# A change to a kernel

A Trainium2 kernel in Tile for eight cores. Each change is traced through the code before it is run; then its result is given, and at the end why.

## The inputs

From the reference program:

~~~python
D_MODEL = 1024
BATCH = 1
SEQ = 256
DEPTH = 2
HEAD_DIM = 64
D_MIX = D_MODEL
N_HEADS_TOTAL = D_MIX // HEAD_DIM
N_HEADS_DIL = N_HEADS_TOTAL // 2
N_LRU_BLOCKS = N_HEADS_TOTAL // 4
N_HEADS_SB = N_HEADS_TOTAL // 4
W_DIL = N_HEADS_DIL * HEAD_DIM
W_LRU = N_LRU_BLOCKS * HEAD_DIM
W_SB = N_HEADS_SB * HEAD_DIM
D_IN = 4 * W_DIL + 2 * W_LRU + 4 * W_SB
ROPE_DIM = HEAD_DIM // 4
ROPE_THETA = 500000.0
DILATED_PATTERNS = ((128, 1), (512, 4), (2048, 16))
CONV_WIDTH = 4
LRU_C = 8.0
Q_BLOCK = 128
EPS = 1e-6
kernel_name = 'hybrid_dilated_rglru_stickbreaking'
_drawn_inputs = setup_float32
def setup_float32(seed: int = 0) -> dict:
    key = jax.random.key(0)
    ks = jax.random.split(key, 13)
    f32 = jnp.float32
    x = jax.random.normal(ks[0], (BATCH, SEQ, D_MODEL), f32)
    norm_gain = 1.0 + 0.02 * jax.random.normal(ks[1], (DEPTH, D_MODEL), f32)
    w_in = jax.random.normal(ks[2], (DEPTH, D_MODEL, D_IN), f32) * D_MODEL ** -0.5
    conv_w = jax.random.normal(ks[3], (DEPTH, CONV_WIDTH, W_LRU), f32) * CONV_WIDTH ** -0.5
    conv_b = 0.01 * jax.random.normal(ks[4], (DEPTH, W_LRU), f32)
    gate_a_w = jax.random.normal(ks[5], (DEPTH, N_LRU_BLOCKS, HEAD_DIM, HEAD_DIM), f32) * HEAD_DIM ** -0.5
    gate_a_b = 0.01 * jax.random.normal(ks[6], (DEPTH, N_LRU_BLOCKS, HEAD_DIM), f32)
    gate_x_w = jax.random.normal(ks[7], (DEPTH, N_LRU_BLOCKS, HEAD_DIM, HEAD_DIM), f32) * HEAD_DIM ** -0.5
    gate_x_b = 0.01 * jax.random.normal(ks[8], (DEPTH, N_LRU_BLOCKS, HEAD_DIM), f32)
    u = jax.random.uniform(ks[9], (DEPTH, W_LRU), f32, minval=0.9, maxval=0.999)
    a0 = u ** (1.0 / LRU_C)
    lru_lambda = jnp.log(a0) - jnp.log1p(-a0)
    w_out = jax.random.normal(ks[10], (DEPTH, D_MIX, D_MODEL), f32) * D_MIX ** -0.5
    final_gain = 1.0 + 0.02 * jax.random.normal(ks[11], (D_MODEL,), f32)
    return {'x': x, 'norm_gain': norm_gain, 'w_in': w_in, 'conv_w': conv_w, 'conv_b': conv_b,
            'gate_a_w': gate_a_w, 'gate_a_b': gate_a_b, 'gate_x_w': gate_x_w, 'gate_x_b': gate_x_b,
            'lru_lambda': lru_lambda, 'w_out': w_out, 'final_gain': final_gain}
def setup_float32(seed=0):
    import zlib
    import numpy as np
    out = dict(_drawn_inputs(seed))
    spreads = {}
    factors = {'norm_gain': 4.688,
     'conv_b': 3.54,
     'gate_a_b': 29.979,
     'gate_x_b': 26.581,
     'final_gain': 8.008}
    for name, (base, spread) in spreads.items():
        noise = np.random.default_rng([zlib.crc32(name.encode()), seed]).standard_normal(out[name].shape)
        drawn = base * np.exp(spread * noise) if base else spread * noise
        out[name] = __import__('jax').numpy.asarray(drawn.astype(out[name].dtype))
    for name, factor in factors.items():
        out[name] = (out[name] * factor).astype(out[name].dtype)
    return out
def setup_inputs():
    return {k: jnp.asarray(v).astype(jnp.bfloat16) for k, v in setup_float32(0).items()}
~~~

## The kernel

This version passes the check below.

~~~python
import numpy as np
import ml_dtypes
from concourse import mybir
import concourse.bass as bass
from concourse.libnrt import PhysicalAddress
from concourse.replica_groups import get_dma_mask_from_physical, logical_to_physical_core_id
BF = mybir.dt.bfloat16
F32 = mybir.dt.float32
HF = mybir.dt.float16
AF = mybir.ActivationFunctionType
ALU = mybir.AluOpType
AX = mybir.AxisListType
ET = mybir.EngineType
NEG = -30000.0
EPS = 1e-6
LOW = -43.0
A0, B0, L0, G0, V0, NC = 0, 128, 256, 384, 512, 608
CORES = ("core_a", "core_b", "hbm")
PAIR = ("core_a", "core_b")
GROUPS = [list(range(8))]
def input_shard_spec():
    return {
        "w_out": (None, None, CORES),
        "conv_w": (None, None, PAIR),
        "conv_b": (None, PAIR),
        "gate_a_w": (None, PAIR, None, "hbm"),
        "gate_a_b": (None, PAIR, "hbm"),
        "gate_x_w": (None, PAIR, None, "hbm"),
        "gate_x_b": (None, PAIR, "hbm"),
        "lru_lambda": (None, CORES),
        "final_gain": (CORES,),
    }
def _tables():
    bf = ml_dtypes.bfloat16
    q = np.arange(128)[:, None]
    k = np.arange(128)[None, :]
    def logc(delta):
        c = ((delta >= 0) & (delta <= 128)).astype(np.float64)
        c += (delta >= 0) & (delta % 4 == 0)
        c += (delta >= 0) & (delta % 16 == 0)
        v = np.where(c > 0, np.log(np.maximum(c, 1)), NEG)
        return v
    cb = np.stack([logc(q - k), logc(128 + q - k), logc(q - k)], axis=1).astype(np.float16)
    pos = np.arange(256, dtype=np.float64)
    inv = 500000.0 ** (-np.arange(0, 16, 2, dtype=np.float64) / 16)
    ang = inv[:, None] * pos[None, :]
    s = 8.0 ** -0.5
    c16 = np.concatenate([np.cos(ang), np.cos(ang)], 0) * s
    s16 = np.concatenate([-np.sin(ang), np.sin(ang)], 0) * s
    rope = np.concatenate([c16, s16, 0 * s16, s16], 0).astype(np.float32)
    sel = np.zeros((8, 64, 32))
    for r in range(8):
        for j in range(32):
            sel[r, (r % 2) * 32 + j, j] = 1.0
    return cb, rope, sel.astype(bf)
def flat(ap):
    return ap.rearrange("p a b -> p (a b)")
def kernel(tc, ins, outs):
    nc = tc.nc
    out = outs[0]
    x_d, w_d, wo_d = ins["x"], ins["w_in"], ins["w_out"]
    cb_np, rope_np, sel_np = _tables()
    cb_d = nc.inline_tensor(cb_np, name="cb")
    rope_d = nc.inline_tensor(rope_np, name="rope")
    sel_d = nc.inline_tensor(sel_np, name="sel")
    V, S, P, T = nc.vector, nc.scalar, nc.gpsimd, nc.tensor
    with tc.sbuf_pool(name="sb", bufs=1) as sb, tc.psum_pool(name="ps", bufs=1) as ps, \
            nc.allow_non_contiguous_dma(reason="small parameter loads"), \
            tc.manual_schedule(engines={ET.PE, ET.Activation, ET.DVE, ET.SP, ET.Pool}):
        def tl(shape, dt, name):
            return sb.tile(shape, dt, name=name)
        def pt(shape, tag, dt=F32):
            return ps.tile(shape, dt, tag=tag, name=tag)
        xn = tl([128, 2, 1024], BF, "xn")
        ng = tl([8, 128], BF, "ng")
        gw = tl([64, 2, 96], BF, "gw")
        gbt = tl([128, 2], BF, "gbt")
        bcol = tl([128, 2], F32, "bcol")
        bx = tl([64, 2], F32, "bx")
        gwd = tl([64, 2, 3, 2, 32], BF, "gwd")
        cw = tl([64, 2, 4], BF, "cw")
        cvb = tl([64, 2], BF, "cvb")
        lam = tl([64, 2], BF, "lam")
        S.preload_act_table_set("natural_log_exp_and_others")
        for c, eng in ((0, nc.sync), (512, nc.sync)):
            eng.dma_start(out=xn[:, :, c:c + 512], in_=x_d[0].rearrange("(t p) d -> p t d", p=128)[:, :, c:c + 512])
        nc.scalar.dma_start(out=ng[:], in_=ins["norm_gain"][0, :].rearrange("(k p) -> k p", p=128))
        nc.scalar.dma_start(out=cvb[:], in_=ins["conv_b"][:, :].rearrange("l c -> c l"))
        pid = nc.sync.partition_id()
        pair = pid >> 1
        w = [tl([128, 8, NC], BF, f"w{l}") for l in range(2)]
        wo = [tl([128, 8, 128], BF, f"wo{l}") for l in range(2)]
        def wload(l, c0, n, src):
            nc.sync.dma_start(
                out=w[l][:, :, c0:c0 + n],
                in_=w_d[l].rearrange("(k p) e -> p k e", p=128)[:, :, bass.ds(src, n)])
        def wload_qk(l):
            wload(l, A0, 64, pid * 64)
            wload(l, B0, 64, pid * 64 + 512)
        def wload_gates(l):
            wload(l, G0, 64, pid * 64 + 1536)
            wload(l, G0 + 64, 32, pid * 32 + 2304)
            wload(l, G0 + 96, 32, pid * 32 + 3328)
        def wload_v(l):
            wload(l, V0 + 64, 32, pid * 32 + 3072)
            wload(l, V0, 64, pid * 64 + 1024)
        def wload_x(l):
            wload(l, L0, 64, pair * 64 + 2048)
        def wload_qs(l):
            wload(l, A0 + 64, 64, pair * 64 + 2560)
        def wload_ks(l):
            wload(l, B0 + 64, 64, pair * 64 + 2816)
        def woload(l):
            nc.sync.dma_start(out=wo[l][0:64, :, :], in_=wo_d[l, 0:512, :].rearrange("(r p) e -> p r e", p=64))
            nc.sync.dma_start(out=wo[l][64:96, :, :], in_=wo_d[l, 512:768, :].rearrange("(r p) e -> p r e", p=32))
            nc.sync.dma_start(out=wo[l][96:128, :, :], in_=wo_d[l, 768:1024, :].rearrange("(r p) e -> p r e", p=32))
        xs_nat = tl([128, 2, 128], BF, "xs_nat")
        hgb = tl([128, 1], BF, "hgb")
        wload_qk(0)
        nc.sync.dma_start(out=gw[:, 0, 64:96], in_=sel_d[bass.ds(pid, 1), :, :].rearrange("a i o -> i (a o)"))
        wload_x(0)
        wload_qs(0)
        wload_ks(0)
        wload_gates(0)
        wload_v(0)
        nc.sync.dma_start(out=xs_nat[:], in_=x_d[0].rearrange("(t p) d -> p t d", p=128)[:, :, bass.ds(pid * 128, 128)])
        nc.sync.dma_start(out=hgb[:], in_=ins["norm_gain"][1, bass.ds(pid * 128, 128)].rearrange("(p a) -> p a", a=1))
        woload(0)
        wload_x(1)
        wload_qk(1)
        wload_qs(1)
        wload_gates(1)
        cwf = tl([64, 2, 4], F32, "cwf")
        xl = [tl([64, 259], HF, f"xl{l}") for l in range(2)]
        wc = [tl([64, 4, 96], BF, f"wc{l}") for l in range(2)]
        def prep_conv(l, eng):
            for j in range(4):
                eng.tensor_scalar(wc[l][:, j, :], gw[:, l, :], cwf[:, l, j:j + 1], None, ALU.mult)
        def prep_rot(l, c):
            dst = L0 + (64 if c == A0 else 96)
            P.tensor_copy(w[l][:, :, dst:dst + 8], w[l][:, :, c + 8:c + 16])
            P.tensor_copy(w[l][:, :, dst + 8:dst + 16], w[l][:, :, c:c + 8])
        zer = tl([128, 256], HF, "zer")
        V.memset(zer[:], 0.0)
        for l in range(2):
            V.memset(w[l][:, :, L0 + 80:L0 + 96], 0.0)
            V.memset(w[l][:, :, L0 + 112:L0 + 128], 0.0)
        gen = tl([128, 8, 128], HF, "gen")
        V.memset(gen[:, 0, :], 0.0)
        for l in range(2):
            V.memset(xl[l][:, 0:3], 0.0)
        P.affine_select(out=gen[:, 0, :], in_=gen[:, 0, :], pattern=[[-1, 128]], base=0, channel_multiplier=1, compare_op=ALU.not_equal, fill=1.0)
        rope = tl([128, 2, 256], F32, "rope")
        V.memset(rope[:, 0, :], 8.0 ** -0.5)
        V.memset(rope[:, 1, :], 0.0)
        P.dma_start(out=gw[:, :, 0:32], in_=ins["gate_a_w"][:, 0, :, :].rearrange("l i o -> i l o"))
        P.dma_start(out=gw[:, :, 32:64], in_=ins["gate_x_w"][:, 0, :, :].rearrange("l i o -> i l o"))
        P.dma_start(out=cw[:], in_=ins["conv_w"][:, :, :].rearrange("l w c -> c l w"))
        P.dma_start(out=gbt[0:32, :], in_=ins["gate_a_b"][:, 0, :].rearrange("l c -> c l"))
        P.dma_start(out=gbt[64:96, :], in_=ins["gate_x_b"][:, 0, :].rearrange("l c -> c l"))
        P.dma_start(out=rope[0:16, 0, :], in_=rope_d[0:16, :])
        P.dma_start(out=rope[64:112, 1, :], in_=rope_d[16:64, :])
        prep_rot(0, A0)
        P.dma_start(out=lam[0:32, :], in_=ins["lru_lambda"][:, :].rearrange("l c -> c l"))
        prep_rot(0, B0)
        cb = tl([128, 3, 128], HF, "cbt")
        P.dma_start(out=cb[:], in_=cb_d[:, :, :])
        P.tensor_copy(cwf[:], cw[:])
        V.memset(gen[:, 1:4, :], 0.0)
        for i in (1, 3):
            P.affine_select(out=gen[:, i, :], in_=gen[:, i, :], pattern=[[1, 128]], base=0, channel_multiplier=-1, compare_op=ALU.is_gt, fill=NEG)
        V.memset(gen[:, 4, :], -1.0)
        P.affine_select(out=gen[:, 4, :], in_=gen[:, 4, :], pattern=[[-1, 128]], base=0, channel_multiplier=1, compare_op=ALU.is_ge, fill=0.0)
        V.memset(gen[:, 5, :], -1.0)
        V.memset(gen[:, 6:8, :], 0.0)
        shc = flat(gen[:, 6:8, :])
        P.affine_select(out=shc, in_=shc, pattern=[[-1, 256]], base=1, channel_multiplier=1, compare_op=ALU.not_equal, fill=1.0)
        ident, zmask, tri, mones = gen[:, 0, :], gen[:, 1:4, :], gen[:, 4, :], gen[:, 5, :]
        fg = tl([128, 128], BF, "fg")
        P.dma_start(out=fg[:], in_=ins["final_gain"][:].partition_broadcast(128))
        onesr = tl([128, 128], HF, "onesr")
        V.memset(onesr[:], 1.0)
        onec = tl([128, 1], BF, "onec")
        V.memset(onec[:], 1.0 / 1024)
        epst = tl([128, 1], F32, "epst")
        V.memset(epst[:], EPS)
        hight = tl([128, 1], F32, "hight")
        V.memset(hight[:], -LOW)
        dmy = pt([128, 256], "D")
        def dummy(n):
            for _ in range(n):
                T.matmul(dmy[:], zer[:, 0:128], zer[:], start=True, stop=True)
        dummy(18)
        hgain = tl([128, 1], F32, "hgain")
        lamf = tl([64, 2], F32, "lamf")
        le = tl([64, 2], F32, "le")
        lsl = tl([64, 2], F32, "lsl")
        ss = tl([128, 2, 2], F32, "ss")
        junk = tl([128, 512], BF, "junk")
        junk2 = tl([128, 512], BF, "junk2")
        for i in range(2):
            c = slice(i * 512, i * 512 + 512)
            S.activation(junk[:], xn[:, 0, c], AF.Square, accum_out=ss[:, i, 0:1])
            V.scalar_tensor_tensor(junk2[:], xn[:, 1, c], 1.0, xn[:, 1, c], ALU.mult, ALU.mult, accum_out=ss[:, i, 1:2])
        V.tensor_tensor(ss[:, 0, :], ss[:, 0, :], ss[:, 1, :], ALU.add)
        rs = tl([128, 2], F32, "rs")
        dr = tl([128, 2, 128], HF, "dr")
        S.activation(rs[:], ss[:, 0, :], AF.Ln, scale=1.0 / 1024, bias=epst[:])
        S.activation(rs[:], rs[:], AF.Exp, scale=-0.5)
        ngp = pt([128, 8], "m")
        ngT = tl([128, 8], F32, "ngT")
        T.matmul(ngp[:], ng[:], gen[0:8, 0, 0:8], start=True, stop=True)
        V.tensor_copy(ngT[:], ngp[:])
        for t in range(2):
            V.tensor_scalar(dr[:, t, :], ident, rs[:, t:t + 1], None, ALU.mult)
        dummy(2)
        hT = tl([128, 8, 256], HF, "hT")
        def trans(k):
            tp = pt([128, 256], ("tp1", "Z", "B", "A", "m", "G")[k % 6])
            for t in range(2):
                T.matmul(tp[:, t * 128:(t + 1) * 128], xn[:, t, k * 128:(k + 1) * 128], dr[:, t, :], start=(t == 0), stop=(t == 1))
            if k % 2 == 0:
                V.tensor_scalar(hT[:, k, :], tp[:], ngT[:, k:k + 1], None, ALU.mult)
            else:
                S.mul(hT[:, k, :], tp[:], ngT[:, k:k + 1])
        bps = []
        def prep_bias_pe(l):
            if l == 0:
                V.tensor_copy(gbt[32:64, :], gbt[0:32, :])
                V.tensor_copy(gbt[96:128, :], gbt[64:96, :])
            V.tensor_copy(gwd[:, l], gw[:, l, :].rearrange("p (g c) -> p g c", g=3).unsqueeze(2).to_broadcast([64, 3, 2, 32]))
            g = gwd[:, l].rearrange("p g a c -> p (g a c)")
            bp = pt([128, 2], "G")
            bps.append(bp)
            T.matmul(bp[:, 0:1], g[:, 0:128], cvb[:, l:l + 1], start=True, stop=True)
            T.matmul(bp[0:64, 1:2], g[:, 128:192], cvb[:, l:l + 1], start=True, stop=True)
        def prep_bias_add(l):
            bp = bps[l]
            V.tensor_tensor(bcol[:, l:l + 1], bp[:, 0:1], gbt[:, l:l + 1], ALU.add)
            V.tensor_copy(bx[:, l:l + 1], bp[0:64, 1:2])
        yall = [tl([128, 8, 256], HF, f"yall{l}") for l in range(2)]
        hall = tl([128, 2, 8, 128], BF, "hall")
        hg = tl([128, 256], BF, "hg")
        sqo = tl([128, 256], BF, "sqo")
        ssp = tl([128, 2], F32, "ssp")
        ssall = tl([128, 8, 2], F32, "ssall")
        finall = [tl([128, 8, 64], F32, f"finall{t}") for t in range(2)]
        fssall = [tl([128, 8, 1], F32, f"fssall{t}") for t in range(2)]
        hown = tl([128, 256], BF, "hown")
        for l in range(2):
            W = w[l]
            Y = yall[l]
            sends = tc.collective(replica_groups=GROUPS, shared_outs=[Y[:]], sems=3)
            ycc = sends.__enter__()
            def hk(k, t=None):
                if l == 0:
                    return hT[:, k, :] if t is None else hT[:, k, t * 128:(t + 1) * 128]
                return hall[:, :, k, :] if t is None else hall[:, t, k, :]
            def projT(tag, c0):
                p = pt([128, 256], tag)
                for k in range(8):
                    T.matmul(p[:], W[:, k, c0:c0 + 128], hk(k), start=(k == 0), stop=(k == 7))
                return p
            def half(p, c0, t):
                for k in range(8):
                    T.matmul(p[:, t * 128:(t + 1) * 128], W[:, k, c0:c0 + 128], hk(k, t), start=(k == 0 and t == 0), stop=(k == 7 and t == 1))
            gs = tl([128, 256], F32, f"gs{l}")
            eg = tl([128, 256], F32, f"eg{l}")
            sg = tl([128, 256], F32, f"sg{l}")
            eri = tl([128, 128], F32, f"eri{l}")
            qT = tl([128, 256], HF, f"qT{l}")
            kT = tl([128, 256], HF, f"kT{l}")
            tqk = tl([32, 2, 256], HF, f"tqk{l}")
            Cr, Sr, rbc, rtok = rope[:, 0, :], rope[:, 1, :], None, None
            if l == 0:
                pL = pt([128, 256], "L")
                def mmL(k):
                    T.matmul(pL[:], W[:, k, L0:L0 + 128], hk(k), start=(k == 0), stop=(k == 7))
                for k in range(8):
                    trans(k)
                    if k >= 6:
                        mmL(k - 6)
                for k in range(2, 8):
                    mmL(k)
                prep_conv(0, V)
                S.copy(xl[l][:, 3:259], pL[0:64, :])
                pA = projT("A", A0)
                pB = projT("B", B0)
                prep_bias_pe(0)
                V.tensor_tensor(qT[:], pA[:], Cr, ALU.mult)
                V.tensor_tensor(tqk[:, 0, :], pL[64:96, :], Sr[64:96, :], ALU.mult)
                V.tensor_tensor(tqk[:, 1, :], pL[96:128, :], Sr[96:128, :], ALU.mult)
                V.tensor_copy(lamf[0:32, :], lam[0:32, :])
                V.tensor_copy(lamf[32:64, :], lam[0:32, :])
                S.activation(le[:], lamf[:], AF.Abs)
                S.activation(le[:], le[:], AF.Exp, scale=-1.0)
                S.activation(le[:], le[:], AF.Ln, bias=1.0)
            else:
                pL = pt([128, 256], "L")
                pA = pt([128, 256], "A")
                half(pL, L0, 0)
                half(pA, A0, 0)
                ssr = tl([128, 2], F32, "ssr")
                V.tensor_reduce(ssr[:], ssall[:].rearrange("p r t -> p t r"), AX.X, ALU.add)
                rtok = tl([128, 2], HF, "rtok")
                S.activation(ssr[:], ssr[:], AF.Ln, bias=epst[:])
                S.activation(rtok[:], ssr[:], AF.Exp, scale=-0.5)
                rp = pt([128, 256], "Z")
                for t in range(2):
                    T.matmul(rp[:, t * 128:(t + 1) * 128], rtok[:, t:t + 1].to_broadcast([128, 128]), ident, start=(t == 0), stop=(t == 1))
                rbc = tl([128, 256], F32, "rbc")
                S.copy(rbc[:], rp[:])
                crt = tl([128, 2, 256], F32, "crt")
                half(pL, L0, 1)
                half(pA, A0, 1)
                P.tensor_tensor(crt[:, 0, :], rope[:, 0, :], rbc[:], ALU.mult)
                V.tensor_tensor(crt[64:128, 1, :], rope[64:128, 1, :], rbc[64:128, :], ALU.mult)
                V.tensor_tensor(xl[l][:, 3:259], pL[0:64, :], rbc[0:64, :], ALU.mult)
                Cr, Sr = crt[:, 0, :], crt[:, 1, :]
            def conv(tag, n, c0):
                p = pt([n, 128], tag)
                for j in range(4):
                    for b in range(n // 32):
                        hf, c = b % 2, c0 + 32 * (b // 2)
                        T.matmul(p[32 * b:32 * b + 32, :], wc[l][:, j, c:c + 32], xl[l][:, j + 128 * hf:j + 128 * hf + 128],
                                 start=(j == 0), stop=(j == 3))
                return p
            def gate_clamp():
                V.tensor_scalar(eri[:], pg[:], bcol[:, l:l + 1], LOW, ALU.add, ALU.max)
            if l == 1:
                pB = projT("B", B0)
                V.tensor_tensor(qT[:], pA[:], Cr, ALU.mult)
                V.tensor_tensor(tqk[:, 0, :], pL[64:96, :], Sr[64:96, :], ALU.mult)
                V.tensor_tensor(tqk[:, 1, :], pL[96:128, :], Sr[96:128, :], ALU.mult)
            pg = conv("m", 128, 0)
            P.tensor_tensor(qT[0:32, :], qT[0:32, :], tqk[:, 0, :], ALU.add)
            V.tensor_tensor(kT[:], pB[:], Cr, ALU.mult)
            if l == 0:
                prep_bias_add(0)
            gate_clamp()
            S.activation(eri[:], eri[:], AF.Exp, scale=-1.0)
            S.activation(eri[:], eri[:], AF.Ln, bias=1.0)
            la = tl([64, 3, 128], F32, f"la{l}")
            a, ix, m = (la[:, i, :] for i in range(3))
            hs = tl([128, 256], F32, f"hs{l}")
            hl = hs[64:96, :]
            if l == 1:
                V.tensor_tensor(kT[0:32, :], kT[0:32, :], tqk[:, 1, :], ALU.add)
                pW = pt([128, 3, 128], "L")
                T.matmul(flat(pW[:]), ident, flat(zmask), start=True, stop=False)
            pZ = pt([128, 3, 128], "Z")
            T.matmul(flat(pZ[:, 0:2, :]), kT[64:128, 0:128], qT[64:128, :], start=True, stop=False)
            T.matmul(pZ[:, 2, :], kT[64:128, 128:256], qT[64:128, 128:256], start=False, stop=True)
            pG = projT("G", G0)
            ez = tl([128, 3, 128], F32, f"ez{l}")
            V.scalar_tensor_tensor(ez[:], pZ[:], -LOW, zmask, ALU.min, ALU.add)
            S.activation(ez[:], ez[:], AF.Exp)
            S.activation(eri[:], eri[:], AF.Exp, scale=-1.0)
            if l == 0:
                V.tensor_tensor(kT[0:32, :], kT[0:32, :], tqk[:, 1, :], ALU.add)
                V.tensor_scalar(lamf[:], lamf[:], 0.0, 8.0, ALU.min, ALU.mult)
                V.scalar_tensor_tensor(lsl[:], le[:], -8.0, lamf[:], ALU.mult, ALU.add)
            S.activation(a, eri[0:64, :], AF.Exp, scale=lsl[:, l:l + 1])
            sp = tl([128, 3, 128], HF, f"sp{l}")
            S.activation(sp[:], ez[:], AF.Ln, bias=1.0)
            pS = pt([128, 3, 128], "A")
            T.matmul(flat(pS[:]), ident, flat(cb[:]), start=True, stop=False)
            T.matmul(pS[:, 0, :], qT[0:64, 0:128], kT[0:64, 0:128], start=False, stop=False)
            T.matmul(flat(pS[:, 1:3, :]), qT[0:64, 128:256], kT[0:64, :], start=False, stop=True)
            px = conv("m", 64, 64)
            if l == 0:
                pW = pt([128, 3, 128], "L")
                T.matmul(flat(pW[:]), ident, flat(zmask), start=True, stop=False)
            pv = pt([128, 2, 96], "tp1")
            for t in range(2):
                for k in range(8):
                    T.matmul(pv[:, t, :], hk(k, t), W[:, k, V0:V0 + 96], start=(k == 0), stop=(k == 7))
            T.matmul(flat(pW[:]), tri, flat(sp[:]), start=False, stop=False)
            T.matmul(pW[:, 1, :], mones, sp[:, 2, :], start=False, stop=True)
            if l == 0:
                gs = pG
            else:
                V.tensor_tensor(gs[:], pG[:], rbc[:], ALU.mult)
            V.tensor_scalar(eg[:], gs[:], LOW, None, ALU.max)
            V.tensor_tensor(m, a, a, ALU.mult)
            nm = tl([128, 2], F32, f"nm{l}")
            V.tensor_reduce(nm[:, 0:1], pS[:, 0, :], AX.X, ALU.max, negate=True)
            V.tensor_reduce(nm[:, 1:2], flat(pS[:, 1:3, :]), AX.X, ALU.max, negate=True)
            V.scalar_tensor_tensor(ix, px[:], bx[:, l:l + 1], eri[64:128, :], ALU.add, ALU.mult)
            pe = tl([128, 3, 128], HF, f"pe{l}")
            sm = tl([128, 2], F32, f"sm{l}")
            S.activation(m, m, AF.Ln, scale=-0.9999999, bias=1.0)
            S.activation(eg[:], eg[:], AF.Exp, scale=-1.0)
            S.activation(m, m, AF.Exp, scale=0.5)
            S.activation(pe[:, 0, :], pS[:, 0, :], AF.Exp, bias=nm[:, 0:1], accum_out=sm[:, 0:1])
            S.activation(eg[:], eg[:], AF.Ln, bias=1.0)
            S.activation(flat(pe[:, 1:3, :]), flat(pS[:, 1:3, :]), AF.Exp, bias=nm[:, 1:2], accum_out=sm[:, 1:2])
            V.tensor_tensor(ix, ix, m, ALU.mult)
            v = tl([128, 2, 96], HF, f"v{l}")
            if l == 0:
                V.tensor_copy(v[:], pv[:])
            else:
                V.tensor_tensor(v[:], pv[:], rtok[:].unsqueeze(2).to_broadcast([128, 2, 96]), ALU.mult)
            S.activation(eg[:], eg[:], AF.Exp, scale=-1.0)
            stick = tl([128, 3, 128], HF, f"stick{l}")
            S.activation(stick[:], pW[:], AF.Exp)
            V.tensor_tensor_scan(hl[:, 0:128], a[0:32], ix[0:32], 0.0, ALU.mult, ALU.add)
            pd = pt([128, 2, 32], "tp1")
            T.matmul(pd[:, 0, :], shc[:, 0:128], v[:, 0, 64:96], start=True, stop=False)
            T.matmul(pd[:, 1, :], shc[:, 128:256], v[:, 0, 64:96], start=False, stop=False)
            T.matmul(pd[:, 1, :], shc[:, 0:128], v[:, 1, 64:96], start=False, stop=True)
            rsm = tl([128, 2], F32, f"rsm{l}")
            V.reciprocal(rsm[:], sm[:])
            V.tensor_tensor_scan(hl[:, 128:256], a[32:64], ix[32:64], hl[:, 127:128], ALU.mult, ALU.add)
            dg = tl([128, 2, 128], HF, f"dg{l}")
            for t in range(2):
                V.tensor_scalar(dg[:, t, :], ident, rsm[:, t:t + 1], None, ALU.mult)
            dv = tl([128, 2, 32], HF, f"dv{l}")
            V.tensor_tensor(dv[:], pd[:], v[:, :, 64:96], ALU.subtract)
            dummy(3)
            pPT = pt([128, 3, 128], "B")
            pT = tl([128, 3, 128], HF, f"pT{l}")
            for b in range(3):
                T.matmul(pPT[:, b, :], pe[:, b, :], dg[:, (b + 1) // 2, :], start=True, stop=True)
            S.copy(pT[:], pPT[:])
            pys = pt([32, 256], "Z")
            T.matmul(pys[:], v[:, 0, 64:96], shc, start=True, stop=False)
            T.matmul(pys[:, 128:256], v[:, 1, 64:96], shc[:, 0:128], start=False, stop=False)
            T.matmul(pys[:], dv[:, 0, :], flat(stick[:, 0:2, :]), start=False, stop=False)
            T.matmul(pys[:, 128:256], dv[:, 1, :], stick[:, 2, :], start=False, stop=True)
            py = pt([64, 256], "B")
            T.matmul(py[:], v[:, 0, 0:64], flat(pT[:, 0:2, :]), start=True, stop=False)
            T.matmul(py[:, 128:256], v[:, 1, 0:64], pT[:, 2, :], start=False, stop=True)
            dummy(13 if l == 0 else 9)
            y = tl([128, 256], HF, f"y{l}")
            V.tensor_tensor(sg[:], gs[:], eg[:], ALU.mult)
            V.tensor_tensor(y[64:96, :], hl, sg[64:96, :], ALU.mult)
            V.tensor_tensor(y[96:128, :], pys[:], sg[96:128, :], ALU.mult)
            V.tensor_tensor(y[0:64, :], py[:], sg[0:64, :], ALU.mult)
            if l == 0:
                for t in range(2):
                    P.memset(finall[t][:], 0.0)
                    P.memset(fssall[t][:], 0.0)
                P.tensor_copy(gw[:, 1, 64:96], gw[:, 0, 64:96])
                prep_conv(1, P)
                prep_rot(1, A0)
                prep_rot(1, B0)
            pieces, groups = ((64, 96), (96, 128), (0, 64)), ((0, 128),)
            incs = [ycc.remote_dma_broadcast_einops(Y[p0:p1], y[p0:p1, :], remote_sem=ycc.sems[i], repeat="R p f -> S p R f")
                    for i, (p0, p1) in enumerate(pieces)]
            for i, (p0, p1) in enumerate(pieces):
                ycc.wait_inc(ycc.sems[i], incs[i], acquire=[Y[p0:p1]])
            sends.__exit__(None, None, None)
            if l == 0:
                V.memset(w[1][:, 0, B0 + 64:B0 + 65], 0.0)
                V.memset(w[1][:, 0, V0:V0 + 1], 0.0)
                V.memset(w[1][:, 0, V0 + 64:V0 + 65], 0.0)
                wload_ks(1)
                wload_v(1)
                prep_bias_pe(1)
                prep_bias_add(1)
                V.tensor_copy(hgain[:], hgb[:])
                sends = tc.collective(replica_groups=GROUPS, shared_outs=[hall[:], ssall[:]], sems=3)
                hcc = sends.__enter__()
                po = [pt([128, 128], "AL"[t]) for t in range(2)]
                pss = pt([128, 2], "B")
                for t in range(2):
                    T.matmul(po[t][:], xs_nat[:, t, :], ident, start=True, stop=False)
                for t in range(2):
                    for r in range(8):
                        T.matmul(po[t][:], wo[0][:, r, :], Y[:, r, t * 128:(t + 1) * 128], start=False, stop=(r == 7))
                for t in range(2):
                    c = slice(t * 128, t * 128 + 128)
                    S.mul(hg[:, c], po[t][:], hgain[:])
                    S.activation(sqo[:, c], po[t][:], AF.Square)
                    T.matmul(pss[:, t:t + 1], sqo[:, c], onec[:], start=(t == 0), stop=(t == 1))
                for t in range(2):
                    V.tensor_copy(hown[:, t * 128:(t + 1) * 128], po[t][:])
                V.tensor_copy(ssp[:], pss[:])
                dummy(5)
                inc0 = hcc.remote_dma_broadcast_einops(hall[:, 0], hg[:, 0:128], remote_sem=hcc.sems[0], repeat="R p f -> S p R f")
                inc1 = hcc.remote_dma_broadcast_einops(ssall[:], ssp[:], remote_sem=hcc.sems[1], repeat="R p f -> S p R f")
                inc2 = hcc.remote_dma_broadcast_einops(hall[:, 1], hg[:, 128:256], remote_sem=hcc.sems[2], repeat="R p f -> S p R f")
                hcc.wait_inc(hcc.sems[0], inc0, acquire=[hall[:, 0]])
                hcc.wait_inc(hcc.sems[1], inc1, acquire=[ssall[:]])
                hcc.wait_inc(hcc.sems[2], inc2, acquire=[hall[:, 1]])
                sends.__exit__(None, None, None)
                V.memset(wo[1][:, 0, 0:1], 0.0)
                woload(1)
            else:
                fin = [tl([128, 64], F32, f"fin{t}") for t in range(2)]
                fss = [tl([128, 1], F32, f"fss{t}") for t in range(2)]
                sends = tc.collective(replica_groups=GROUPS, shared_outs=[finall[0][:], finall[1][:], fssall[0][:], fssall[1][:]], sems=4)
                fcc = sends.__enter__()
                po = [pt([128, 128], "AG"[t]) for t in range(2)]
                for t in range(2):
                    T.matmul(po[t][:], hown[:, t * 128:(t + 1) * 128], ident, start=True, stop=False)
                for i, (p0, p1) in enumerate(groups):
                    for t in range(2):
                        for r in range(8):
                            T.matmul(po[t][:], Y[p0:p1, r, t * 128:(t + 1) * 128], wo[1][p0:p1, r, :], start=False, stop=(r == 7))
                for t in range(2):
                    S.activation(junk[:, 0:128], po[t][:], AF.Square, accum_out=fss[t][:])
                    V.tensor_tensor(fin[t][:].bitcast(BF), po[t][:], fg[:], ALU.mult)
                for arm in tc.SwitchCoreId([ET.Pool], n=512):
                    rank = arm.logical % 8
                    cores = [logical_to_physical_core_id(arm.logical - rank + r, arm.node_id_4) for r in range(8)]
                    masks = [get_dma_mask_from_physical(c, cores[0]) for c in cores]
                    root = PhysicalAddress.from_phys(cores[0], node_id=arm.pa.node_id)
                    parts = ((fssall[0], fss[0]), (finall[0], fin[0]), (fssall[1], fss[1]), (finall[1], fin[1]))
                    for i, (dst, src) in enumerate(parts):
                        fcc.remote_dma(dst[:, rank, :], src[:], remote_sem=fcc.sems[i], pid=root.pnc, routing_id=root.rid,
                                       dma_engine_mask=masks[rank])
                    if rank == 0:
                        for i, (dst, src) in enumerate(parts):
                            fcc.wait_inc(fcc.sems[i], sum(m.bit_count() for m in masks), acquire=[dst[:]])
                sends.__exit__(None, None, None)
                fr = tl([128, 2], F32, "fr")
                ot = tl([128, 2, 1024], BF, "ot")
                for t in range(2):
                    V.tensor_reduce(fr[:, t:t + 1], fssall[t][:, :, 0], AX.X, ALU.add)
                    S.activation(fr[:, t:t + 1], fr[:, t:t + 1], AF.Ln, scale=1.0 / 1024, bias=epst[:])
                    S.activation(fr[:, t:t + 1], fr[:, t:t + 1], AF.Exp, scale=-0.5)
                for t, c, n, eng in ((0, 0, 2, nc.sync), (0, 2, 6, nc.scalar), (1, 0, 8, nc.sync)):
                    V.tensor_scalar(ot[:, t, c * 128:(c + n) * 128].rearrange("p (r c) -> p r c", r=n), finall[t][:, c:c + n, :].bitcast(BF), fr[:, t:t + 1], None, ALU.mult)
                    eng.dma_start(out=out[0, t * 128:(t + 1) * 128, c * 128:(c + n) * 128], in_=ot[:, t, c * 128:(c + n) * 128])
~~~

## The check

Each version is built for the chip and then run in the instruction-level simulator with its race detector on. The run must end, and the outputs must be finite and agree with the reference within bounds. A version can fail by a data race, a semaphore race, a deadlock, NaN or inf, wrong values, a read of memory that it has not written, or a refusal by the build. The simulator fills memory that was never written with NaN and refuses most reads of bytes that still belong to an earlier tile. Tile gives a tile its slot at its first write; tiles of one tag take their slots in the order in which the code first writes them, while other ready work may be reordered; a deadlock over slots is found when the kernel is built. The race detector takes semaphore waits and drains, with what follows from them, as order. Queue order serves between TensorE's matmuls and transposes, except in the row-tile case below; on another engine it does not order a compute instruction's write after an earlier compute instruction's read, whatever the distance. It also counts as data races, when nothing orders them, two engines on one PSUM bank and 32-partition quadrant, reads included; two matmuls from different row tiles of one tiling mode into one bank and quadrant; and two Pool instructions in which different Q7 cores both read or both write the same 16 partitions, the cores being counted from each operand's start partition. A wait on an engine's compute instruction covers its earlier compute instructions. Most reads of SBUF or PSUM bytes last written under another tensor's name are refused, padding included.

## Change 1, to the kernel above

~~~diff
--- before.py
+++ after.py
@@ -280,11 +280,13 @@
                     trans(k)
                     if k >= 6:
                         mmL(k - 6)
-                for k in range(2, 8):
-                    mmL(k)
+                pA = pt([128, 256], "A")
+                def mmA(k):
+                    T.matmul(pA[:], W[:, k, A0:A0 + 128], hk(k), start=(k == 0), stop=(k == 7))
+                for f, k in ((mmL, 2), (mmL, 3), (mmL, 4), (mmA, 0), (mmA, 1), (mmA, 2), (mmA, 3), (mmL, 5), (mmA, 4), (mmL, 6), (mmA, 5), (mmL, 7), (mmA, 6), (mmA, 7)):
+                    f(k)
                 prep_conv(0, V)
                 S.copy(xl[l][:, 3:259], pL[0:64, :])
-                pA = projT("A", A0)
                 pB = projT("B", B0)
                 prep_bias_pe(0)
                 V.tensor_tensor(qT[:], pA[:], Cr, ALU.mult)
@@ -521,6 +523,6 @@
                     V.tensor_reduce(fr[:, t:t + 1], fssall[t][:, :, 0], AX.X, ALU.add)
                     S.activation(fr[:, t:t + 1], fr[:, t:t + 1], AF.Ln, scale=1.0 / 1024, bias=epst[:])
                     S.activation(fr[:, t:t + 1], fr[:, t:t + 1], AF.Exp, scale=-0.5)
-                for t, c, n, eng in ((0, 0, 2, nc.sync), (0, 2, 6, nc.scalar), (1, 0, 8, nc.sync)):
+                for t, c, n, eng in ((0, 0, 4, nc.sync), (0, 4, 4, nc.scalar), (1, 0, 8, nc.sync)):
                     V.tensor_scalar(ot[:, t, c * 128:(c + n) * 128].rearrange("p (r c) -> p r c", r=n), finall[t][:, c:c + n, :].bitcast(BF), fr[:, t:t + 1], None, ALU.mult)
                     eng.dma_start(out=out[0, t * 128:(t + 1) * 128, c * 128:(c + n) * 128], in_=ot[:, t, c * 128:(c + n) * 128])
~~~

### Trace

1. The diff, in order.
- Hunk 1a: the loop `for k in range(2, 8): mmL(k)` goes; `pA = pt([128, 256], "A")` and `mmA(k)` come in, and fourteen calls interleave mmL 2..7 with mmA 0..7. Touches PSUM tags "L" and "A", `W[:, k, A0:A0+128]`, `hT`.
- Hunk 1b: `pA = projT("A", A0)` after `S.copy(xl...)` goes.
- Hunk 2: the final output split for t=0 changes from columns 2+6 blocks to 4+4. Touches `ot`, `finall[0]`, `out`, the sync and scalar queues.

2. Coverage of the call list. The mmL calls are 2, 3, 4, 5, 6, 7 in order; together with `mmL(k - 6)` at k=6 and 7, which gives 0 and 1, all eight occur once. start falls on k=0, stop on k=7. The mmA calls are 0,1,2,3 then 4,5,6,7: eight, in order, start first and stop last. Same sums as `projT("A", A0)`.

3. Do two open accumulation groups clash? The Trainium skill's PSUM page says that a first_mm clears written-bits over its whole 2 KiB bank in the quadrants written. pL is tag "L", pA tag "A"; pool tiles are padded to one bank, and with bufs=1 each tag has its own slot. Tags: D, m, tp1, Z, B, A, G, L: eight banks. The start of mmA(0) therefore clears only A's bank, while L keeps its bits for mmL(5).

4. Slot of tag "A". In `trans`, `("tp1", "Z", "B", "A", "m", "G")[k % 6]` gives "A" to k=3 only; k=6 uses tp1 and k=7 uses Z. The k=3 tile is read by `S.mul(hT[:, 3, :], tp[:], ...)`, since 3 is odd. The new pA is first written at mmA(0), after all trans calls in code order. Its first write must wait for the S.mul of k=3. Can that wait close a cycle? S.mul(3) needs trans(3), `ngT` and nothing later on PE; PE has issued trans(3) long before. ScalarE before it: squares, Ln, Exp, S.mul(1). None depends on mmL or mmA. No cycle.

5. Is the tile's declaration earlier than the write a concern? `pt` only names the tile; the slot comes at the first write. Next "A" user is pS at T.matmul(flat(pS)), after `V.tensor_tensor(qT[:], pA[:], Cr, ALU.mult)` has read pA. Unchanged.

6. hT operands. mmA(0) reads `hT[:, 0, :]` written by V, mmA(7) reads `hT[:, 7, :]` written by S. mmL(7) stands before mmA(6) and mmA(7); mmL(5) needs S.mul(5), issued before. Tile derives the waits from tile accesses, so any order is covered. All are writes by trans(0..7), traced before the list.

7. W operand: `W[:, k, A0:A0+128]` is columns 0..127. Columns 0..63 come from `wload_qk(0)`, 64..127 from `wload_qs(0)`, both traced earlier. mmL reads columns 256..383, from `wload_x(0)`, the memsets at L0+80.. and L0+112.., and `prep_rot(0, A0)`/`(0, B0)` on Pool. PE now waits for the A loads before mmL(5). The DMAs are on SP before any PE-dependent wait, and `prep_rot` reads A columns anyway; does any of them depend on PE? No: the first loads have no producers.

8. Readers of pL and pA. `S.copy(xl[l][:, 3:259], pL[0:64, :])` follows mmL(7), while mmA(6), mmA(7) write bank A: different banks, no collision. `prep_conv(0, V)` touches SBUF only. `V.tensor_tensor(qT, pA, ...)` follows mmA(7) by a semaphore. pB remains after. V and S reads of pL (partitions 64..127 versus 0..63) are in different quadrants and unchanged.

9. Closure `mmA` in the l == 0 branch: pA is bound in the kernel scope before the call, W is w[0], hk tests l == 0. At l=1, pA is rebound and mmA is not called.

10. Hunk 2. Triples: (0,0,4): `ot[:, 0, 0:512]`, `rearrange(... r=4)` gives [128,4,128]. `finall[0][:, 0:4, :].bitcast(BF)`: F32 [128,4,64] becomes [128,4,128]; shapes agree. (0,4,4): columns 512..1023, finall 4:8. (1,0,8): all. The pieces tile 0..1023 without overlap, so `out` rows 0..127 are whole.

11. DMA on scalar: waits for the V write of `ot[:, 0, 512:1024]`; the scalar engine's earlier fr activations for t=1 precede it and do not depend on it. Both stores write disjoint DRAM ranges.

12. Weighing. The riskiest new access is mmA(0) into bank A while L's group is open and trans(3)'s tile may still be live; `S.mul(hT[:, k, :], tp[:], ...)` for k=3 comes earlier in the trace and frees the slot, and the separate bank keeps the bits. Forecast: the version should pass.

Verdict before the run: it passes the check (chance of passing: 95 in 100).

### Result

The version passed the check.

## Why change 1 passed

A near version deadlocked:

~~~text
concourse.bass_interp.DeadlockException: Deadlock detected!
Tile D_309 (needed by I-313, InstMatmult from kernel.py::285) is waiting for a slot of tag 'D' (without tag= or offset=, a tile's tag is its name) of pool 'ps' (bufs=1); all of that tag's slots are held by D_208.
If the tiles on a line above must be live at the same time, raise bufs= for their tag or give some of them another tag.
Core 0, ins I-314, InstMatmult from kernel.py::285 deadlocked waiting for instruction I-313, InstMatmult from kernel.py::285 to start in instruction I-314
[cut]
~~~

From that version to this one:

~~~diff
--- before.py
+++ after.py
@@ -281,5 +281,5 @@
                     if k >= 6:
                         mmL(k - 6)
-                pA = pt([128, 256], "D")
+                pA = pt([128, 256], "A")
                 def mmA(k):
                     T.matmul(pA[:], W[:, k, A0:A0 + 128], hk(k), start=(k == 0), stop=(k == 7))
~~~

The place most likely to break is the slot that `pA` takes while pL's group is open. In this version it is `pA = pt([128, 256], "A")`. The only earlier tile of tag "A" is the one from `trans(3)`, whose last reader is `S.mul(hT[:, k, :], tp[:], ngT[:, k:k + 1])`; that stands before `mmA(0)` and needs nothing from it, so the slot frees. The next "A" tile, pS, is first written after `V.tensor_tensor(qT[:], pA[:], Cr, ALU.mult)` has read pA.

The near version differs only in the tag, "D". That slot belongs to `dmy`, one tile first written by `dummy(18)` and written again by `dummy(2)` and, later than `mmA`, by `dummy(3)`, `dummy(13 if l == 0 else 9)` and `dummy(5)`. A tile frees its slot only after all its accessors, and with `bufs=1` the new tile would have to wait for matmuls that come after it in the fixed PE order. The message says the same: D_309 waits for a slot of tag 'D' "held by D_208", at an InstMatmult of line 285, which by the second diff is the matmul in `mmA`; D_309 is therefore `pA`, and D_208 is `dmy`, the only other tile of that tag.

The interleaving itself is sound: tags "L" and "A" are separate banks, so the start at `mmA(0)` clears no written-bits of pL, which the Trainium skill's PSUM page limits to one bank and the quadrants written.

The trace in hindsight. The forecast was right. Step 4 decided it: it found the one earlier holder of tag "A", `trans(3)`, and its reader, and showed that the reader does not wait on `mmA`. Step 5 covered the next holder, and step 3 the two open groups in separate banks. Step 3 lists "D" among the eight tags but does not follow `dmy`, which lives from `dummy(18)` to the last `dummy` call of the second layer; the actual tag never meets it, so the verdict did not need it. The pass settles the slot question of step 4 and the output split of step 10 for the build and the simulator; no chip run is shown.

To carry over. When a matmul group is moved earlier or given a PSUM tag of a `bufs=1` pool, list every tile of that tag and check that the last access of the earlier holder comes before the new tile's first write in the fixed engine order.
